# A change to a kernel

A Trainium2 kernel in Tile. Each change is traced through the code before it is run; then its result is given, and at the end why.

## The inputs

From the reference program:

~~~python
D_MODEL = 1024
BATCH = 1
SEQ = 1024
DEPTH = 2
GRID_W = 64
CTX_LEN = 256
N_EVEN = (DEPTH + 1) // 2
N_ODD = DEPTH // 2
D_FF = -(-8 * D_MODEL // (3 * 256)) * 256
RMS_EPS = 1e-6
FOURIER_CH = D_MODEL // 2
FOURIER_GROUPS = 4
FOURIER_GDIM = FOURIER_CH // FOURIER_GROUPS
HY_CH = D_MODEL - FOURIER_CH
HY_ORDER = 2
HY_SHORT = 3
HY_BANDS = 16
HY_EMB = 1 + 2 * HY_BANDS
HY_FILTER_HID = 64
HY_FAST_DECAY = 0.3
HY_SLOW_DECAY = 1.5
HY_DECAY_TARGET = 1e-2
AB_IN = FOURIER_CH + (HY_ORDER + 1) * HY_CH
NA_HEADS = 16
NA_HEAD_DIM = D_MODEL // NA_HEADS
NA_KH_MAX = 8
NA_KW = 16
NA_QCOLS = NA_KW
NA_KCOLS = 2 * NA_KW
kernel_name = "hybrid_fnet_hyena_natten_dit"
_drawn_inputs = setup_inputs
def setup_inputs(seed: int = 0) -> dict:
    key = jax.random.key(seed)
    ks = jax.random.split(key, 26)
    D = D_MODEL
    def nrm(k, shape, s):
        return jax.random.normal(k, shape, jnp.float32) * s
    return {
        "x": nrm(ks[0], (BATCH, SEQ, D), 1.0),
        "c": nrm(ks[1], (BATCH, D), 1.0),
        "ctx": nrm(ks[2], (BATCH, CTX_LEN, D), 1.0),
        "c_ctx": nrm(ks[3], (D,), 1.0),
        "ada_w": nrm(ks[4], (DEPTH, D, 6 * D), 0.5 * D ** -0.5),
        "ada_b": nrm(ks[5], (DEPTH, 6 * D), 0.02),
        "norm1_g": 1.0 + nrm(ks[6], (DEPTH, D), 0.02),
        "norm2_g": 1.0 + nrm(ks[7], (DEPTH, D), 0.02),
        "ffn_w_gate": nrm(ks[8], (DEPTH, D, D_FF), D ** -0.5),
        "ffn_w_up": nrm(ks[9], (DEPTH, D, D_FF), D ** -0.5),
        "ffn_w_down": nrm(ks[10], (DEPTH, D_FF, D), D_FF ** -0.5),
        "ab_w_in": nrm(ks[11], (N_EVEN, D, AB_IN), D ** -0.5),
        "ab_w_out": nrm(ks[12], (N_EVEN, FOURIER_CH + HY_CH, D), D ** -0.5),
        "hy_conv_w": nrm(ks[13], (N_EVEN, HY_SHORT, (HY_ORDER + 1) * HY_CH), HY_SHORT ** -0.5),
        "hy_conv_b": nrm(ks[14], (N_EVEN, (HY_ORDER + 1) * HY_CH), 0.02),
        "hy_f_w1": nrm(ks[15], (N_EVEN, HY_EMB, HY_FILTER_HID), HY_EMB ** -0.5),
        "hy_f_b1": nrm(ks[16], (N_EVEN, HY_FILTER_HID), 0.02),
        "hy_f_freq": 1.0 + nrm(ks[17], (N_EVEN, HY_FILTER_HID), 0.02),
        "hy_f_w2": nrm(ks[18], (N_EVEN, HY_FILTER_HID, HY_FILTER_HID), HY_FILTER_HID ** -0.5),
        "hy_f_b2": nrm(ks[19], (N_EVEN, HY_FILTER_HID), 0.02),
        "hy_f_w3": nrm(ks[20], (N_EVEN, HY_FILTER_HID, 2 * HY_ORDER * HY_CH), HY_FILTER_HID ** -0.5),
        "hy_bias": nrm(ks[21], (N_EVEN, HY_ORDER, HY_CH), 0.5),
        "na_w_qkv": nrm(ks[22], (N_ODD, D, 3 * D), D ** -0.5),
        "na_w_out": nrm(ks[23], (N_ODD, D, D), D ** -0.5),
        "na_rpb": nrm(ks[24], (N_ODD, NA_HEADS, 2 * NA_KH_MAX - 1, 2 * NA_KW - 1), 0.1),
        "final_g": 1.0 + nrm(ks[25], (D,), 0.02),
    }
def setup_inputs(seed=0):
    import zlib
    import numpy as np
    out = dict(_drawn_inputs(seed))
    spreads = {}
    factors = {'norm1_g': 8.0,
     'norm2_g': 6.653,
     'hy_conv_b': 8.0,
     'hy_f_w1': 3.333,
     'hy_f_b1': 8.0,
     'hy_f_freq': 8.0,
     'hy_f_w2': 2.947,
     'hy_f_b2': 8.0,
     'hy_f_w3': 3.165,
     'na_rpb': 8.0,
     'final_g': 2.813}
    for name, (base, spread) in spreads.items():
        noise = np.random.default_rng([zlib.crc32(name.encode()), seed]).standard_normal(out[name].shape)
        drawn = base * np.exp(spread * noise) if base else spread * noise
        out[name] = __import__('jax').numpy.asarray(drawn.astype(out[name].dtype))
    for name, factor in factors.items():
        out[name] = (out[name] * factor).astype(out[name].dtype)
    return out
~~~

## The kernel

This version passes the check below. Parts that the changes do not touch are left out, as marked.

~~~python
import math
from contextlib import ExitStack, nullcontext
import numpy as np
import concourse.bass as bass
import concourse.tile as tile
from concourse import mybir
from concourse.masks import make_identity
F32 = mybir.dt.float32
F32R = mybir.dt.float32r
F16 = mybir.dt.float16
AF = mybir.ActivationFunctionType
ALU = mybir.AluOpType
AX = mybir.AxisListType.X
MUL, ADD, SUB, MAX, MIN = ALU.mult, ALU.add, ALU.subtract, ALU.max, ALU.min
P = 128
D = 1024
KB = D // P
# ... lines 18 to 46 left out
def _blk(m):
    kk, n = m.shape
    return m.reshape(kk // P, P, n).transpose(1, 0, 2)
def hyena_consts(L):
    f = np.float32
    H = L // 2
    nb = H // P
# ... lines 54 to 69 left out
    wa = win[ia].reshape(nb, P, HC)
    wb = win[ib].reshape(nb, P, HC)
# ... lines 72 to 96 left out
    def fwd(mats, by_freq):
        out = np.zeros((4, nb, P, 2, nb, P), np.float16)
        for i, m in enumerate(mats):
            for j, part in enumerate(_parts16(m)):
                b = part.reshape(nb, P, nb, P)
                out[i, :, :, j] = b.transpose(2, 1, 0, 3) if by_freq else b
        return out.reshape(4, nb, P, 2 * nb * P)
# ... lines 104 to 116 left out
    for i, m in enumerate(ff):
        for j, part in enumerate(_parts16(m.reshape(nb, P, 2, H // 2))):
# ... lines 119 to 121 left out
    out["ff"] = fold.reshape(4, 2, P, 2 * H)
# ... lines 123 to 131 left out
    for e in (0, 1):
        for j, part in enumerate(_parts16(vf[2 * e][:Q])):
            vfe[:, :, e, j] = part.reshape(nq, P, nb, P).transpose(2, 1, 0, 3)
        for j, part in enumerate(_parts16(vi[2 * e][:, :Q])):
            vie[e, :, :, j] = part.reshape(nb, P, Q)
        i, swap = (1, True) if e == 0 else (3, False)
        for j, part in enumerate(_parts16(halves(vf[i], swap))):
            vfo[:, :, e, j] = part.reshape(nb, P, nb, P).transpose(2, 1, 0, 3)
        for j, part in enumerate(_parts16(halves(vi[i].T, swap).T)):
            vio[:, e, :, :, j] = part.reshape(nb, P, 2, Q).transpose(2, 0, 1, 3)
    vie = vie.reshape(2, 2, nq, P, 2, Q).transpose(1, 3, 0, 2, 4, 5)
    vio = vio[:, ::-1].transpose(0, 3, 1, 2, 4, 5)
    out.update(vfe=vfe.reshape(nb, P, 2 * H), vfo=vfo.reshape(nb, P, 4 * H),
               vke=vie.reshape(2, P, 4 * H), vko=vio.reshape(2, P, 8 * H))
    for k, v in (("vje", vie), ("vjo", vio)):
        out[k] = v.reshape(v.shape[:-1] + (2, P)).transpose(5, 0, 1, 2, 3, 4, 6).reshape(2, 2, P, -1)
# ... lines 148 to 150 left out
    nb = H // P
# ... lines 152 to 156 left out
def make_consts():
# ... lines 158 to 170 left out
    for i, m in enumerate((c, s)):
        for j, part in enumerate(_hilo(m)):
            fc[i, :, j] = part.reshape(4, P, 512)
# ... lines 174 to 216 left out
class Builder:
# ... lines 218 to 226 left out
        self.pko = ent(tc.tile_pool(name="pk", bufs=4))
        self.pw = ent(tc.tile_pool(name="pw", bufs=2))
        self.pp = ent(tc.tile_pool(name="pp", bufs=6, space=bass.MemoryType.PSUM))
        self.pq = ent(tc.tile_pool(name="pq", bufs=2, space=bass.MemoryType.PSUM))
# ... lines 231 to 234 left out
        self.held = False
# ... lines 236 to 254 left out
        self.tk = (getattr(self, "tk", 0) + 1) % 8
# ... lines 256 to 259 left out
        return self.pko.tile([P, w], dt, tag="tk", name=self.nm("tk"))
    def PS(self):
        self.pk = (self.pk + 1) % self.banks
        return self.PQ() if self.pk >= 6 else self.pp.tile([P, 512], F32, tag="ps", name=self.nm("ps"))
    def PP(self):
        return self.pp.tile([P, 512], F32, tag="ps", name=self.nm("ps"))
    def PQ(self):
        return self.pq.tile([P, 512], F32, tag="pq", name=self.nm("pq"))
    def W(self, tag, name, dt=F32, w=1024):
        return self.pw.tile([P, w], dt, tag=tag, name=self.nm(name), bufs=4 if tag == "ws" else 2)
    def C(self, w, dt=F32, p=P):
        return self.cp.tile([p, w], dt, name=self.nm("c"), tag=self.nm("ct"))
    def DR(self, shape):
        return self.dr.tile(shape, F32, name=self.nm("d"), tag=self.nm("dt"))
    def ld(self, out, in_):
        self.last_ld = self.nc.sync.dma_start(out, in_).ins
# ... lines 276 to 280 left out
        if self.taps is not None and name in self.taps:
# ... lines 282 to 284 left out
    def mm(self, o, l, r, st, sp):
        self.last_mm = self.nc.tensor.matmul(o, l, r, start=st, stop=sp).ins
# ... lines 287 to 291 left out
    def pair2(self, tags=("wh", "wl")):
        return [self.W(g, n, F32R) for g, n in zip(tags, ("wh", "wl"))]
    def shifted(self, tag, name, w=1024):
        return self.W(tag, name, F32R, SLOT)[:, SHIFT:SHIFT + w]
    def pair1(self):
        return self.shifted("wh", "wh"), self.shifted("wl", "wl")
    def pair3(self):
        self.p3 = (self.p3 + 1) % 4
        tags = ("ws", "ws") if self.p3 % 2 == 0 else ("wh", "wl")
        return [self.shifted(g, n) for g, n in zip(tags, ("wh", "wl"))]
    def weights(self, src, w=1024, cut=False, keep=None, wide=False, load=None, sums=None):
        st = self.S4() if wide else self.W("ws", "ws")
# ... lines 304 to 307 left out
        (load or self.ld)(st.rearrange("p (n k) -> p n k", n=cut) if cut else st[:, :w], src)
# ... lines 309 to 312 left out
    def mat(self, w, dt=F32R):
        self.mk ^= 1
        return self.W(("wh", "wl")[self.mk], "mat", dt, w)
    def cmat(self, w, src, view=None, small=False, shift=False):
# ... lines 317 to 321 left out
        st = self.W("ws", "cs", F16, w)
# ... lines 323 to 330 left out
    def cmat2(self, src, shift=False):
        st = self.W("ws", "cs", F16, 2048)
        self.ld(st, src)
        out = []
        for j in (0, 1):
# ... lines 336 to 341 left out
            out.append(m)
        return out
    def cast(self, w, src):
        self.mj = (self.mj + 1) % 4
        m = self.W(("wh", "ws", "wl", "ws")[self.mj], "mat", F32R, w)
# ... lines 347 to 357 left out
    def lin(self, wh, wl, off, ks, x, pcs, view=lambda x: x):
        acc = {pc: self.PS() for pc in pcs}
        n = len(ks)
        for i, kb in enumerate(ks):
            sl = slice(off + i * P, off + (i + 1) * P)
            for w, part in ((wh, 0), (wh, 1), (wl, 0)):
                for pc in pcs:
                    self.mm(acc[pc][:, :WID[pc]], w[:, sl], view(x.ap(part, kb, pc)),
                            i == 0 and w is wh and part == 0, i == n - 1 and w is wl)
        return acc
    def new_act(self, pcs=PCS, wide=True, blocks=range(KB)):
        act = Act()
        for pc in (0, 1):
            for b in blocks if pc in pcs else ():
                if wide:
                    t = self.S4(F32R)
                    act.put(0, b, pc, t[:, :512])
                    act.put(1, b, pc, t[:, 512:])
                else:
                    act.put(0, b, pc, self.S2(F32R))
                    act.put(1, b, pc, self.S2(F32R))
        if 2 in pcs:
            bl = list(blocks)
            for i in range(0, len(bl), 2):
                for part in (0, 1):
                    t = self.S2(F32R)
                    for j in range(2):
                        act.put(part, bl[i + j], 2, t[:, j * 256:(j + 1) * 256])
        return act
    def new_act16(self, pc, b):
        act = Act()
        w = WID[pc]
        t = self.S4(F16, 2048) if pc < 2 else self.S2(F16, 1024)
        for k in range(4):
            act.put(k % 2, b + k // 2, pc, t[:, k * w:k * w + w])
        return act
    def setup(self):
        nc, a = self.nc, self.a
        self.ident = self.C(P)
        make_identity(nc, self.ident)
        self.ones = self.C(P)
        nc.vector.memset(self.ones, 1.0)
        self.eps = self.C(1)
        nc.vector.memset(self.eps, EPS)
        self.mask = self.C(4)
        self.gs = self.C(40)
        self.ada = {(l, c): self.C(48) for l in (0, 1) for c in (0, 1)}
        self.adab = self.C(96)
    def setup_late(self):
        a = self.a
        self.ld(self.mask, a["mask"])
        self.ld(self.gs, a["gs"])
# ... lines 410 to 416 stand in the diff
        def columns(m, ps):
            col = self.PS()
            for j in (0, 1):
                row = self.G()
                nc.vector.tensor_copy(row[0:2, :], ps[j][0:2, :])
                for k in range(4):
                    nb = 4 * j + k
                    with self.follow(last):
                        self.mm(col[:, 2 * nb:2 * nb + 2], row[0:2, k * P:(k + 1) * P], self.ident[0:2, 0:2], True, True)
            sl = slice(m * 8, m * 8 + 8)
            for c in (0, 1):
                t = self.ada[(0, c)]
                nc.vector.tensor_tensor(t[:, sl], col[:, 0:16].rearrange("p (n c) -> p c n", c=2)[:, c],
                                        self.adab[:, sl], ADD)
                if m == 1:
                    nc.vector.scalar_tensor_tensor(t[:, sl], t[:, sl], 1.0, self.gs[:, 0:8], op0=ADD, op1=MUL)
        ps = {}
        for m in (1, 0):
            ps[m] = [self.PP(), self.PP()]
            for kb in range(KB):
                w = self.W("ws", "ws") if m == 0 and kb > KB - 3 else self.S4()
                self.ldr(w, a["ada_k"][m, kb])
                for j in (0, 1):
                    last = nc.tensor.matmul(ps[m][j][0:2, :], cond[:, 2 * kb:2 * kb + 2], w[:, j * 512:(j + 1) * 512],
                                            start=kb == 0, stop=kb == KB - 1).ins
                yield
        for m in (1, 0):
            columns(m, ps[m])
    def load_cond(self, conds=(0, 1), wide=True, act=True):
        self.cond = []
        for nme in [("c", "c_ctx")[i] for i in conds]:
            t = self.S4() if wide else None
            t = [t[:, :512], t[:, 512:]] if wide else [self.S2(), self.S2()]
            for j, x in enumerate(t):
                self.ld(x, self.a[nme][:, j * 512:(j + 1) * 512].partition_broadcast(P))
                if act:
                    self.nc.scalar.activation(x, x, AF.Silu)
            self.cond.append(t)
    def ada_group(self, l, m, conds, where):
        nc, a = self.nc, self.a
        def load(nb):
            if where == "ws":
                t = self.W("ws", "ws")
                self.ld(t, a["ada_w"][l, nb])
                return [t[:, :512], t[:, 512:]]
            t = self.mat(1024, F32) if where == "mat" else self.S4()
            (self.ld if where == "mat" else self.ldr)(t, a["ada_w"][l, nb])
            return [t[:, :512], t[:, 512:]]
        ahead = l == 0 and m < 5
        ready = [load(m * 8)] if ahead else []
        for nb in range(m * 8, m * 8 + 8):
            if not ahead or nb < m * 8 + 7:
                ready.append(load(nb + len(ready)))
            self.ada_block(l, nb, ready.pop(0), conds)
            yield
        self.ada_done(l, m, conds)
    def ada_block(self, l, nb, st, conds):
        for c in reversed(conds):
            half = self.pt.tile([P, 2], F32, tag="ah", name=self.nm("ah"))
            init = self.adab[:, l * 48 + nb:l * 48 + nb + 1]
            for j in (0, 1):
                o = st[j] if c == 0 else self.T()
                to = self.ada[(l, c)][:, nb:nb + 1] if j else half[:, 0:1]
                self.nc.vector.tensor_tensor_reduce(o, st[j], self.cond[c][j], 1.0, init, MUL, ADD, to)
                init = to
    def ada_done(self, l, m, conds):
        sl = slice(m * 8, m * 8 + 8)
        for c in conds:
            t = self.ada[(l, c)]
            if m in (1, 4):
                g = (0 if m == 1 else 2) + l
                self.nc.vector.scalar_tensor_tensor(t[:, sl], t[:, sl], 1.0, self.gs[:, g * 8:g * 8 + 8],
                                                    op0=ADD, op1=MUL)
    def ada_stream(self, groups, n):
        blocks = [(l, m, m * 8 + k, conds) for l, m, conds in groups for k in range(8)]
        def step(b, st):
            l, m, nb, conds = b
            self.ada_block(l, nb, [st[:, :512], st[:, 512:]], conds)
            if nb % 8 == 7:
                self.ada_done(l, m, conds)
        own = [self.S4() for _ in range(3)]
        for k in range(0, n, 3):
            with self.follow(self.last_hi):
                for t, b in zip(own, blocks[k:k + 3]):
                    self.lda(t, self.a["ada_w"][b[0], b[2]])
            yield
            with self.follow(self.last_lo):
                for t, b in zip(own, blocks[k:k + 3]):
                    step(b, t)
            yield
        for k, b in enumerate(blocks[n:]):
            t = own[k % 3]
            with self.follow(self.last_ldr):
# ... lines 510 to 515 stand in the diff
        for m in ms:
            yield from self.ada_group(0, m, (0, 1), where)
    def ada_col(self, l, pc, m, b):
        return self.ada[(l, 1 if pc == 2 else 0)][:, m * 8 + b:m * 8 + b + 1]
    def square(self, x, b, pc):
        nc = self.nc
        w = WID[pc]
        t = self.TK()
        nc.scalar.activation(t[:, :w], x, AF.Square)
        if pc not in self.sq:
            self.sq[pc] = [t[:, :w]]
        else:
            acc = self.sq[pc][0]
            nc.vector.tensor_tensor(acc, acc, t[:, :w], ADD)
    def rms_begin(self, pc, accs=None, c0=0):
        return self.rms_root(*self.rms_sum(pc, accs, c0))
    def rms_sum(self, pc, accs=None, c0=0):
        n = WID[pc] // P
        accs = accs or self.sq.pop(pc)
        ps = self.PS() if self.banks == 8 else self.PQ()
        for j in range(n):
            sl = slice(c0 + j * P, c0 + (j + 1) * P)
            for i, acc in enumerate(accs):
                self.mm(ps[:, 2 * j:2 * j + 1], acc[:, sl], self.ones[:, 0:1], i == 0, i == len(accs) - 1)
        return ps, n
    def rms_root(self, ps, n):
        nc = self.nc
        c = self.pt.tile([P, 16], F32, tag="st", name=self.nm("st"))
        nc.scalar.activation(c[:, :n], ps[:, :2 * n].rearrange("p (n k) -> p n k", k=2)[:, :, 0], AF.Sqrt,
                             scale=1.0 / D, bias=self.eps)
        self.last_rec = nc.vector.reciprocal(c[:, :n], c[:, :n]).ins
        return c
    def rms_end(self, pc, c, copy=True):
        nc = self.nc
        w = WID[pc]
        t = self.T()
        for j in range(w // P):
            self.last_mul = nc.scalar.mul(t[:, j * P:(j + 1) * P], self.ident, c[:, j:j + 1]).ins
        ps = self.PS() if self.banks == 8 else self.PQ()
        self.mm(ps[:, :w], self.ones, t[:, :w], True, True)
        if copy:
            nc.scalar.copy(t[:, :w], ps[:, :w])
            return t
        return ps
    def rms(self, pcs):
        cs = [self.rms_begin(pc) for pc in pcs]
        return [self.rms_end(pc, c) for pc, c in zip(pcs, cs)]
    def norm_block(self, x, b, pc, l, m, act, r):
# ... lines 564 to 575 left out
    def first_norm(self, u):
# ... lines 577 to 584 left out
        sq = self.C(10)
# ... lines 586 to 593 left out
        nc.scalar.activation(sq, sq, AF.Sqrt, scale=1.0 / D, bias=self.eps)
# ... lines 595 to 601 left out
        for pc in PCS:
# ... lines 603 to 605 left out
            for b in range(KB):
# ... lines 607 to 609 left out
                if pc < 2:
                    u.t.update(self.new_act(pcs=(pc,), blocks=(b,)).t)
# ... lines 612 to 622 left out
    def filter_mlp(self):
# ... lines 624 to 630 left out
        vec = self.C(3)
# ... lines 632 to 663 left out
        self.alt = self.C(6, F32R)
        self.ldr(self.alt, a["sgn"][:, 512:518])
        self.skip = self.C(8)
# ... lines 667 to 669 left out
    def filter_raw(self, sq, raws, os=(0, 1)):
        nc, a = self.nc, self.a
        nb = 4 if sq == "l" else 1
# ... lines 673 to 677 left out
        ws, todo = [], [(b, s) for b in range(nb) for s in (0, 1)]
        def load():
            if todo:
                ws.append(self.S2())
                self.ld(ws[-1], a["win_" + sq][todo.pop(0)])
# ... lines 683 to 690 left out
        load()
        yield
        for b in range(nb):
            for s, lh in ((0, self.ta[sq]), (1, self.tb[sq])):
                w = ws.pop(0)
                load()
# ... lines 697 to 713 left out
    def filter_sum(self, sq, o, raw):
        nc, a = self.nc, self.a
        nb = 4 if sq == "l" else 1
# ... lines 717 to 740 left out
        if sq == "l":
            tp = self.PP()
# ... lines 743 to 748 left out
        nrm, rn, kap = self.C(4), self.C(4), self.C(4)
# ... lines 750 to 821 left out
    def spectrum_l(self, o, raw, tot):
# ... lines 823 to 851 left out
        def operands():
            for i in classes:
# ... lines 854 to 859 left out
                for p in (0, 1):
                    mt = self.cast2(a["ff_l"][i, p])
                    for k in (0, 1):
                        if i % 2 == 0:
                            if p == 0:
                                even.append(sums(i, k))
# ... lines 866 to 879 left out
        ready = [next(ops), next(ops)]
        yield
        for i in classes:
            cls, eo = i % 2, i // 2
            kept = []
            for p in (0, 1):
# ... lines 886 to 888 left out
                for k in (0, 1):
                    xh, xl, mt = ready.pop(0)
# ... lines 891 to 896 left out
                    ready.append(next(ops, None))
# ... lines 898 to 907 left out
                for f in (0, 1):
# ... lines 909 to 912 left out
                    if cls == 0 or p == 0:
                        t = self.S2()
                        nc.scalar.copy(t, accs[f])
                        kept.append(t)
# ... lines 917 to 943 left out
    def in_proj(self, u, norm, fill, four, conv):
        nc, a = self.nc, self.a
        self.cw = self.C(48)
        self.ld(self.cw, a["conv"])
        self.cws = self.C(48)
# ... lines 949 to 957 left out
        def filled(i):
            todo = [g for g, n in fill for _ in range(n[min(i, len(n) - 1)])]
            if i > 7:
                todo.append(four)
            if i == 14:
                todo.append(conv)
# ... lines 964 to 983 left out
        for pc in PCS:
            accs = [self.PS(), self.PS()]
            for kb in range(KB):
                next(norm, None)
                for r, (wh, wl) in enumerate(pairs):
                    for w, part in ((wh, 0), (wh, 1), (wl, 0)):
                        self.mm(accs[r][:, :WID[pc]], w[:, kb * P:kb * P + P], u.ap(part, kb, pc),
                                kb == 0 and w is wh and part == 0, kb == KB - 1 and w is wl)
# ... lines 992 to 997 left out
        for i, nb in enumerate(order[2:], 2):
            wh, wl = self.weights(a["w_in"][nb])
            acc = {pc: self.PS() for pc in PCS}
            for kb in range(KB):
                for w, part in ((wh, 0), (wh, 1), (wl, 0)):
                    for pc in PCS:
                        self.mm(acc[pc][:, :WID[pc]], w[:, kb * P:kb * P + P], u.ap(part, kb, pc),
                                kb == 0 and w is wh and part == 0, kb == KB - 1 and w is wl)
                next(work, None)
                if i == 2 and kb == 3:
# ... lines 1008 to 1053 left out
    def forward_c(self, o):
# ... lines 1055 to 1057 left out
        PS = self.PS if o == 0 else self.PQ
        if o == 0:
            ms = [self.S2(F32R), self.S2(F32R)]
            for i in range(4):
                self.ldr(ms[i // 2][:, i % 2 * 256:i % 2 * 256 + 256], a["vf_c"][i, 0])
        for j in (0, 1):
# ... lines 1064 to 1068 left out
            tr.append((hi, lo))
        yield
        for cls in (0, 1):
            spec = []
            for i in (cls, 2 + cls):
                xh, xl = tr[(i + i // 2) % 2]
                mt = ms[i // 2][:, i % 2 * 256:i % 2 * 256 + 256] if o == 0 else self.cmat(256, a["vf_c"][i, 0])
# ... lines 1076 to 1079 left out
                spec.append(ps)
# ... lines 1081 to 1119 left out
    def parts(self, after=None):
# ... lines 1121 to 1129 left out
    def turned(self):
        nc = self.nc
        self.tr = []
        for j in range(8):
# ... lines 1134 to 1139 left out
            self.tr.append((hi, lo))
            yield
    def gate_rows(self, pc):
        self.xrow, self.xrev = [], []
        for cb in range(4):
# ... lines 1145 to 1150 left out
            self.xrow.append(x)
            self.xrev.append(r)
# ... lines 1153 to 1201 left out
    def inverse_first(self, ahead):
# ... lines 1203 to 1205 left out
        for j in (0, 1):
            c = []
            for r in (0, 1):
# ... lines 1209 to 1224 left out
                c.append((self.T(), self.T()))
# ... lines 1226 to 1240 left out
            def sums(x0, x1, y0, y1, op, t, ka, kb):
# ... lines 1242 to 1245 left out
                for src, k in ((t, ka), (x0, kb)):
# ... lines 1247 to 1253 left out
    def inverse_last(self, y, fl):
        nc, a = self.nc, self.a
        V = nc.vector
        C, x, late = [], [], []
# ... lines 1258 to 1265 left out
        for r in (0, 1):
            acc = [self.PS() for _ in range(4)]
            first = set()
            ms = self.cmat2(a["vke_l"][r], True)
            for e, m in enumerate(ms):
# ... lines 1271 to 1279 left out
            ms = [self.cmat2(a["vko_l"][r, :, c:c + 2048], True) for c in (0, 2048)]
            if r:
                for cb in range(4):
                    x.append(self.S4())
# ... lines 1284 to 1286 left out
            for cb in range(4):
                for e, i in ((0, 3), (1, 1)):
                    for h, m in enumerate(ms[e]):
# ... lines 1290 to 1297 left out
                if r == 0:
                    V.tensor_tensor(rv, A, B, SUB)
                    C.append(t)
                    continue
                V.tensor_tensor(rv, B, A, SUB)
                y.t.update(self.new_act(pcs=(0, 1), wide=False, blocks=(4 + cb,)).t)
                v = self.T()
                V.tensor_tensor(v, C[cb], t, ADD)
                V.tensor_tensor(C[cb], C[cb], t, SUB)
# ... lines 1307 to 1309 left out
        for cb in range(4):
            V.tensor_tensor(C[cb], C[cb], x[cb][:, 512:], MUL)
            self.split(C[cb], y.ap(0, 4 + cb, 1), y.ap(1, 4 + cb, 1))
    def inverse_c(self, o, y):
# ... lines 1314 to 1319 left out
        ms = {}
        for part, fi, i in mats:
            ms[i] = self.cmat(512, a["vi_c"][0, i, :, 0:1], lambda t: t.rearrange("p (f c) -> p f c", c=512), False, True)
        for cb in range(4):
            for part, fi, i in mats:
                yh, yl = (q[:, cb * P:(cb + 1) * P] for q in Y[(0, i, 0) if i < 2 else (1, i - 2, 0)])
                m = ms[i]
# ... lines 1327 to 1355 left out
    def folded(self, p0, p1, H, q, qn, po_eng):
# ... lines 1357 to 1370 left out
        for k, (src, w) in enumerate(((pe, H), (po, H), (pm, P))):
            hi, lo = [t[:, k * P:k * P + P] for t in both] if both else (self.S2(F32R, w), self.S2(F32R, w))
            self.split(src[:, :w], hi, lo)
            prs.append((hi, lo))
        return prs
    def channels(self, prs, cg, nb, PS):
        outs = []
        both = [self.S2(F32R), self.S2(F32R)] if nb == 1 else None
        for k, (src, off, nbk) in enumerate(((prs[0], 0, nb), (prs[1], 128, nb), (prs[2], 0, 1))):
# ... lines 1380 to 1393 left out
            outs.append((dh, dl))
        return outs
    def fourier_load(self, sq):
# ... lines 1397 to 1401 left out
        return cg, cgf, self.C(4), self.C(4), self.C(4)
# ... lines 1403 to 1442 left out
    def fourier_l(self, y):
# ... lines 1444 to 1462 left out
        for g in range(4):
            ae, ao, am = ops.pop(g)
            ye, yo = self.PP(), self.PP()
# ... lines 1466 to 1490 left out
            y.t.update(self.new_act(pcs=(0, 1), wide=g < 2, blocks=(g,)).t)
# ... lines 1492 to 1494 left out
    def fourier_c(self, y):
# ... lines 1496 to 1504 left out
        for k in range(7):
            if k >= 3:
# ... lines 1507 to 1509 left out
                ps = got.pop(k - 3)
                self.fourier_out(ps[:, 0:128], ps[:, 128:256], raw, P, self.T)
                raws.append(raw)
            if 0 <= k - 2 < 4:
                ae, ao, am = opd.pop(k - 2)
# ... lines 1515 to 1520 left out
            if 0 <= k - 1 < 4:
                opd[k - 1] = self.channels(prs.pop(k - 1), cg, 1, self.PS)
# ... lines 1523 to 1533 left out
    def out_proj(self, wname, y, groups, h, l, m, after, fill, ada):
# ... lines 1535 to 1538 left out
        ready = []
        def fetch():
            next(ada, None)
            if todo:
                g, k, nb = todo.pop(0)
                if k < 2:
                    ready.append(self.weights(a[wname][nb:nb + 2, :, k * 512:k * 512 + 512].rearrange("n p k -> p n k"),
                                              1024, 2))
                else:
                    ready.append(self.weights(a[wname][nb]))
# ... lines 1549 to 1554 left out
        for g, pcs in enumerate(groups):
            if g == 0:
                accs, begun = {}, set()
                for k, nb0 in ((0, 0), (0, 2), (1, 0), (1, 2)):
                    wh, wl = ready.pop(0)
# ... lines 1560 to 1582 left out
            for nb in range(0 if g else 4, KB):
                wh, wl = ready.pop(0)
# ... lines 1585 to 1591 left out
            for _ in ada:
# ... lines 1593 to 1626 left out
    def scale_x(self, l, m):
        nc = self.nc
        ad = self.ada[(l, 0)]
        t, r = self.C(2), self.C(2)
# ... lines 1631 to 1650 left out
    def scale_u_begin(self):
        nc = self.nc
        t = self.cw[:, 20:28]
        for c in (0, 1):
            for j in (0, 1):
                nc.vector.tensor_reduce(t[:, 2 * j + c:2 * j + c + 1], self.ada[(1, c)][:, j * 8:j * 8 + 8], axis=AX, op=MAX,
# ... lines 1657 to 1659 left out
    def scale_u(self, t):
# ... lines 1661 to 1666 left out
        for c in (0, 1):
            ad = self.ada[(1, c)][:, :16]
# ... lines 1669 to 1679 left out
    def weights16(self, src, s):
        st = self.W("ws", "ws")
# ... lines 1682 to 1686 left out
    def scale_w(self, key, groups):
# ... lines 1688 to 1691 left out
        for j, k in enumerate(groups):
            t = self.C(2)
# ... lines 1694 to 1706 left out
    def wino_second(self, h, l, m, r):
        nc = self.nc
        dsh = self.C(4)
        ad = self.ada[(l, 0)]
        nc.vector.tensor_tensor(dsh, ad[:, m * 8 + 4:m * 8 + 8], ad[:, m * 8:m * 8 + 4], SUB)
        def out(key, j, src):
            hi, lo = self.pair((key, j), l == 1 or len(self.X) < 17)
            nc.scalar.copy(hi, src)
            los.append(nc.vector.tensor_tensor(lo, src, self.raw_part(hi), SUB).ins)
# ... lines 1716 to 1724 left out
        for j in range(4):
            t11, t21 = self.raw.pop(j), self.raw.pop(j + 4)
# ... lines 1727 to 1730 left out
            ts.append([t11, t12, None, t21])
# ... lines 1732 to 1768 left out
    def bound(self, src, col):
        with self.follow(self.last_hi):
            self.nc.scalar.activation(self.junk, src, AF.Abs, accum_out=col)
    def hl(self):
        self.mk ^= 1
        return self.W(("wh", "wl")[self.mk], "hl", F16, 2048)
    def wino_weights(self, src, done=None, half=None, key=None):
        nc = self.nc
        st = []
        if half is not None:
            for x in src:
                for c in (0, 512):
                    st.append(half())
                    self.ld(st[-1], x[:, c:c + 512])
            a11, a12, a21, a22 = st
        else:
            for x in src:
                st.append(self.W("ws", "ws"))
# ... lines 1787 to 1794 left out
        elif done is None:
            wh = self.W("wh", "wh", F32R)
            wl = self.W("wl", "wl", F32R)
# ... lines 1798 to 1866 left out
    def ffn(self, l, u, h, hs, second, after, keep=None, begun={}):
# ... lines 1868 to 1893 left out
        else:
            wsums = self.C(4 * NFB)
# ... lines 1896 to 1920 left out
        if l == 0:
            sums2 = self.wsc["next"] = self.C(4 * NFB)
# ... lines 1923 to 1956 left out
        for i in range(NFB // 2):
# ... lines 1958 to 2016 left out
            for k, t in ks:
                sums(k, t)
                if l == 0:
# ... lines 2020 to 2022 left out
                    hidden.append((k, x))
            if i == 0 and u is not None:
                with self.follow(self.last_hi):
                    for t in self.cond:
# ... lines 2027 to 2035 left out
        ad = self.ada[(l, 0)][:, 40:48]
        nc.vector.tensor_scalar(ad, ad, inv[:, 0:1], inv[:, 1:2], op0=MUL, op1=MUL)
        if l == 0:
            nc.vector.tensor_scalar(ad, ad, self.wsc[(0, 1)][1], None, op0=MUL)
            ad = self.ada[(0, 1)][:, 40:48]
            nc.vector.tensor_scalar(ad, ad, inv[:, 0:1], inv[:, 2:3], op0=MUL, op1=MUL)
        self.down(l, bops, sops, hidc, hs, h, todo, after, keep, dsc)
    def down(self, l, bops, sops, hidc, hs, h, todo, after, keep, ds):
# ... lines 2044 to 2047 left out
        def operands(asrc, bsrc, own, last):
# ... lines 2049 to 2053 left out
            f = self.S4() if own < 2 else self.W("ws", "ws")
# ... lines 2055 to 2099 left out
        sets = [[self.PP() for _ in range(4)], [self.PP(), self.PP(), self.PQ(), self.PQ()]]
# ... lines 2101 to 2113 left out
        ready, mark = [], (None, None, None)
        for p, (ak, bk, r, pc, final) in enumerate(seq):
            acc = sets[p % 2]
            late = []
            for i in range(n2):
# ... lines 2119 to 2122 left out
                ops = ready.pop(0) if ready else fetch(p, i)
# ... lines 2124 to 2130 left out
                if p == 6 and i >= n2 - (4 if l else 3):
                    late.append((i, ops))
# ... lines 2133 to 2139 left out
            if p < 6:
                ready = [fetch(p + 1, i) for i in (0, 1)]
# ... lines 2142 to 2164 left out
        if l == 0:
            done = (x for g in (done, after(1)) for x in g)
            acc = [self.PP() for _ in range(4)]
            for kb in range(NFB):
                if kb in (1, 3, 5, 7, 9, 13, 17):
                    hook()
                if kb in (4, 8, 12, 16):
                    load_h((kb // 2 - 2, kb // 2 - 1), 2)
                t = self.S2(F16, 1024)
                f = t[:, 512:].bitcast(F32)
                with self.follow(self.last_ldr):
                    self.ldr(f, hidc[kb // 2][:, kb % 2])
                with self.follow(self.last_hi), self.follow(self.last_lo):
                    self.split_scaled(f, t, ds[:, 2:3])
                f = self.W("ws", "ws") if kb % 5 < 4 else self.S4()
                with self.follow(mark[0]), self.follow(mark[1]), self.follow(mark[2]):
                    self.ld(f.rearrange("p (r k) -> p r k", r=2), w[kb].rearrange("r p k -> p r k"))
                    wh, wl = self.split_scaled(f, self.hl(), ds[:, 0:1])
                for nb in range(KB):
                    o = acc[nb // 2][:, nb % 2 * 256:nb % 2 * 256 + 256]
                    with self.follow(end):
                        for k, (x, c) in enumerate(((wh, 0), (wh, 256), (wl, 0))):
                            m = nc.tensor.matmul(o, x[:, nb * P:(nb + 1) * P], t[:, c:c + 256],
                                                 start=kb == 0 and k == 0 and nb % 2 == 0,
                                                 stop=kb == NFB - 1 and k == 2, skip_group_check=True)
# ... lines 2190 to 2197 left out
    def values(self, u):
        nc, a = self.nc, self.a
        self.vd = self.DR([10 * P, D])
        mx = self.C(20)
        for tbs in ((0, 1, 2, 3), (4, 5, 6, 7, 8, 9)):
            for ch in range(2):
                acc = {tb: self.PS() for tb in tbs}
                for kp in range(4):
                    wh, wl = self.weights16(a["wv"][ch, kp], self.wsc["v"][0])
                    with self.follow(self.end if kp == 0 else None):
                        for tb in tbs:
                            pc, off = (2, (tb - 8) * P) if tb >= 8 else (tb // 4, (tb % 4) * P)
                            for j in (0, 1):
                                kb = 2 * kp + j
                                xh, xl = (u.ap(p, kb, pc)[:, off:off + P] for p in (0, 1))
                                h, lo = (w[:, j * 512:(j + 1) * 512] for w in (wh, wl))
                                self.mm(acc[tb], xh, h, kb == 0, False)
                                self.mm(acc[tb], xh, lo, False, False)
                                self.mm(acc[tb], xl, h, False, kb == KB - 1)
# ... lines 2217 to 2223 left out
        m1, m2 = self.C(1), self.C(1)
        self.vs, self.vsi = self.C(1), self.C(1)
# ... lines 2226 to 2237 left out
    def attn_prep(self, pr, u):
# ... lines 2239 to 2242 left out
        def lin(wh, wl, pc, acc, view=lambda x: x):
            acc[pc] = self.PQ()
            for kb in range(KB):
                for w, part in ((wh, 0), (wh, 1), (wl, 0)):
                    self.mm(acc[pc][:, :WID[pc]], w[:, kb * P:(kb + 1) * P], view(u.ap(part, kb, pc)),
                            kb == 0 and w is wh and part == 0, kb == KB - 1 and w is wl)
# ... lines 2249 to 2253 left out
        def value():
            c = len(filled)
            filled.append(c)
# ... lines 2257 to 2266 left out
            blocks = lambda x, w, b0, k: x[:, b0 * w:(b0 + k) * w].rearrange("p (b c) -> p b c", c=w)
            t = vt[c]
            nc.gpsimd.memset(blocks(t, 65, 0, n)[:, :, 64:65], 1.0)
            nc.scalar.activation(blocks(t, 65, 0, n)[:, :, :64], blocks(st, 64, 0, n), AF.Copy, scale=self.vs)
            for b0, k, lo in self.low_parts(vt, c):
                nc.vector.scalar_tensor_tensor(blocks(lo, 64, 0, k), blocks(st, 64, b0, k), self.vs,
                                               blocks(t, 65, b0, k)[:, :, :64], op0=MUL, op1=SUB)
# ... lines 2274 to 2319 left out
    def attention(self, u, fill):
        self.prep = {}
        self.held = True
# ... lines 2323 to 2328 left out
        load = (x for pr in range(8) for x in self.attn_load(pr))
        items, done = [], 0
        ahead = 1
        for k in range(64 + ahead):
            it = next(load, None)
            if it is not None:
                items.append(it)
# ... lines 2336 to 2351 left out
    def attn_item(self, head, hd, hf, c0, qs, kk, kc, vt, osb, out, cross):
# ... lines 2353 to 2356 left out
        if c0:
            t = self.W("ws", "bias", F32, 768)
# ... lines 2359 to 2370 left out
        for i in (0, 1):
# ... lines 2372 to 2377 left out
            loc.append(ps)
# ... lines 2379 to 2391 left out
        if cross:
            turns.pop(1)
# ... lines 2394 to 2410 left out
        for i in (0, 1):
            c = c0 + i
            ops = []
            for g in range(3):
                ops.append((pts[1 + i], g, c, 2 * (hf + g) + hd))
            for j in range(2):
                ops.append((pts[0], 2 * i + j, 4, 2 * j + hd))
# ... lines 2418 to 2443 left out
    def load_x(self, pc):
# ... lines 2445 to 2451 left out
                self.ld(t, a["ctx_t"][i])
                tiles += [t[:, :256], t[:, 256:]]
            return tiles
        tiles = []
        for b in range(KB):
            if pc == 0 and b % 2 == 0:
                w = self.S4()
            t = self.S2() if pc else w[:, b % 2 * 512:b % 2 * 512 + 512]
            self.ld(t, a["x_t"][b][:, pc * 512:pc * 512 + 512])
            tiles.append(t)
        return tiles
    def run(self):
        nc, a = self.nc, self.a
        self.setup()
        raws = {sq: ({}, {}) for sq in ("l", "c")}
        def weave(main, *others):
            for _ in main:
                for g, n in others:
                    for _ in range(n):
                        next(g, None)
        def drain(g):
            for _ in g:
                pass
        u = Act()
        ng = self.first_norm(u)
        mlp = self.filter_mlp()
        ada1 = self.ada_first()
        self.held = True
        next(ada1)
        next(mlp)
        self.setup_late()
        next(ng)
        next(mlp)
        drain(mlp)
        drain(ada1)
        next(ng)
        def filters():
            gens = [self.filter_raw("l", raws["l"], (o,)) for o in (0, 1)]
            next(gens[0])
            yield
            for o in (0, 1):
                tot = self.filter_sum("l", o, raws["l"][o])
                for k, _ in enumerate(gens[o]):
                    if k > 1 and k % 2 == 0:
                        next(tot)
                    yield
                for k, _ in enumerate(self.spectrum_l(o, raws["l"][o], tot)):
                    if o == 0 and k == 5:
# ... lines 2500 to 2506 stand in the diff
        y = Act()
        def four():
            y.t.update(self.new_act(pcs=(2,), blocks=range(4)).t)
            yield from self.fourier_c(y)
        def conv():
            yield from self.forward_c(0)
            yield from self.inverse_c(0, None)
            y.t.update(self.new_act(pcs=(2,), blocks=range(4, 8)).t)
            yield from self.forward_c(1)
            yield from self.inverse_c(1, y)
        fc, cc = four(), conv()
        self.in_proj(u, ng, ((long, (1, 2, 4, 5, 5, 5, 5, 5, 6, 0)), (filt, (0,) * 9 + (3, 3, 3, 3, 2)),
                             (ada, (0,) * 5 + (1, 1, 2, 1, 2, 1, 2, 1, 2, 1, 2))), fc, cc)
        self.held = False
        for i in range(8):
            self.tap(f"u{i}", u.ap(0, i, 0))
        drain(long)
        drain(ada)
        late = self.late_groups((4,), "s4")
        for g in (filt, fc):
            for _ in g:
                pass
        self.banks = 6
        self.xt, self.sums_due = {}, None
        for _ in self.turned():
            pass
        for k, (fb, cls) in enumerate(((0, 1), (0, 0), (1, 1), (1, 0), (2, 1), (3, 1), (2, 0), (3, 0))):
            for _ in self.unit(0, fb, cls):
                pass
            if k % 4 == 0:
                self.gate_rows(k // 4)
            self.turn_x(k)
            if k in (0, 1, 6):
                next(cc)
        self.parts()
        units = [self.unit(1, fb, cls, self.PQ if k % 4 == 3 else None, k in (2, 3))
                 for k, (fb, cls) in enumerate(((0, 1), (1, 1), (2, 1), (0, 0), (1, 0), (3, 1), (2, 0), (3, 0)))]
        for _ in range(2):
            next(cc)
        for _ in self.inverse_first(units[:4]):
            pass
        for k, g in enumerate(units):
            for _ in g:
                pass
            if k + 4 < 8:
                next(units[k + 4])
        self.parts()
        for i, _ in enumerate(self.inverse_last(y, self.fourier_l(y))):
# ... lines 2555 to 2573 left out
        def after1(pcs):
            spill(h, hs0, pcs)
            if 2 in pcs:
# ... lines 2577 to 2583 left out
                rest.append(rs[1])
            else:
                drain(first)
                rest.append(self.rms((1,))[0])
        def first_row():
            yield from self.wino_first(h, 0, 3, rest.pop())
# ... lines 2590 to 2629 left out
        ad = self.ada[(1, 0)]
        nc.vector.tensor_scalar(ad[:, 40:48], ad[:, 40:48], self.wsc[(1, 1)][1], None, op0=MUL)
        h2, o, h4 = Act(), Act(), Act()
        def load_o(b, pcs, load=None):
            for part in (0, 1):
# ... lines 2635 to 2638 left out
                for pc in pcs:
                    (load or self.ldr)(o.ap(part, b, pc).bitcast(F32), self.od[b][part][:, pc * 512:pc * 512 + 512])
# ... lines 2641 to 2650 left out
        def first_part(pc):
            for nb in range(KB):
                with self.follow(self.last_mul if pc and nb > 1 else None):
                    wh, wl = self.weights(a["w_out2"][nb, :, :768], 768, load=None if pc else self.ldr)
# ... lines 2655 to 2657 left out
                for kb in range(6):
                    if pc == 0 and nb == 0:
                        load_o(kb, (0,), self.ld)
                        yield 1
                    if pc == 0 and nb == 4 + kb // 3:
                        load_o(kb, (1,), self.ld)
                    if kb == 2:
# ... lines 2665 to 2668 left out
                    for w, part in ((wh, 0), (wh, 1), (wl, 0)):
                        self.mm(acc, w[:, kb * P:(kb + 1) * P], by_row(o.ap(part, kb, pc)),
                                kb == 0 and w is wh and part == 0, kb == 5 and w is wl)
# ... lines 2672 to 2704 left out
                (self.ldr if pc == 0 or b0 % 4 else self.ld)(
                    self.out[b0:b0 + n, :, OFF[pc]:OFF[pc] + w].rearrange("b p t -> p b t"),
                    t.rearrange("p (b t) -> p b t", b=n))
                if pc or b0 % 2:
                    yield
        def after4(pc):
            if pc == 0:
                c = self.rms_begin(0)
                yield
                yield from scale_out(0, self.rms_end(0, c))
                return
            c0 = (pc - 3) * 256
            sq = self.TK()
            nc.scalar.activation(sq[:, c0:c0 + 256], h4.ap(0, KB - 1, pc), AF.Square)
            c = self.rms_begin(pc, [self.sq[1][0], sq], c0)
            if pc == 3:
                yield from scale_out(pc, self.rms_end(pc, c, False))
                return
            r = self.rms_end(pc, c, False)
            yield
            y = r[:, :256].rearrange("p (b t) -> p b t", b=1).to_broadcast([P, 2, 256])
            ts = [t[:, j:j + 512] for t in (self.S4(), self.S4()) for j in (0, 512)]
            for b in range(KB):
                j = b % 2
                mul = nc.scalar.mul(ts[b // 2][:, j * 256:j * 256 + 256], h4.ap(0, b, pc), self.gs[:, 32 + b:33 + b]).ins
            for b in range(0, KB, 2):
                x = ts[b // 2].rearrange("p (b t) -> p b t", b=2)
                nc.vector.tensor_tensor(x, x, y, MUL)
                with self.follow(mul):
                    (self.ld if b % 4 else self.lda)(
                        self.out[b:b + 2, :, OFF[pc]:OFF[pc] + 256].rearrange("b p t -> p b t"), x)
        begun = {(0, 0): self.wino_begin(1, 0, 0, self.G)}
        c = self.rms_begin(1)
        begun[(0, 1)] = self.wino_begin(1, 0, 1, self.TK)
        r1 = self.rms_end(1, c)
        for m, x in enumerate(early):
            begun[(0, m)].w.update(x)
            begun[(0, m)].whole = True
        begun[(1, 0)] = self.wino_begin(1, 1, 0, self.G, self.TK)
        begun[(1, 1)] = self.wino_begin(1, 1, 1, self.TK, self.S2)
        begun[(2, 0)] = self.wino_begin(1, 2, 0, self.G, self.S2)
        self.ffn(1, None, h4, hs1, self.wino_second(h2, 1, 3, r1), after4, begun=begun)
def host_layout(i):
    f = {k: np.asarray(v) for k, v in i.items()}
    o = {}
    o["x_t"] = f["x"][0].T.reshape(KB, P, LAT)
    o["ctx_t"] = f["ctx"][0].T.reshape(4, 2, P, CTX).transpose(0, 2, 1, 3).reshape(4, P, 512)
    o["x_row"] = np.concatenate([f["x"][0], f["ctx"][0]]).reshape(10, P, D)
# ... lines 2753 to 2758 stand in the diff
    gs = np.concatenate([f["norm1_g"].reshape(16, P), f["norm2_g"].reshape(16, P), f["final_g"].reshape(8, P)])
    o["gs"] = gs.T
    def wblk(w):
        k, n = w.shape
        return w.reshape(k // P, P, n // P, P).transpose(2, 1, 0, 3).reshape(n // P, P, k)
    o["w_in"] = wblk(f["ab_w_in"][0])
    o["w_out"] = wblk(f["ab_w_out"][0])
    o["w_out2"] = wblk(f["na_w_out"][0])
    o["gate"] = np.stack([wblk(f["ffn_w_gate"][l]) for l in range(2)])
    o["up"] = np.stack([wblk(f["ffn_w_up"][l]) for l in range(2)])
    o["down"] = f["ffn_w_down"].reshape(2, NFB, P, 2, 512).transpose(0, 1, 3, 2, 4)
    qkv = f["na_w_qkv"][0]
    o["wq"] = wblk(qkv[:, :D])
    o["wk"] = wblk(qkv[:, D:2 * D])
    o["wv"] = qkv[:, 2 * D:].reshape(4, 2, P, 2, 512).transpose(3, 0, 2, 1, 4).reshape(2, 4, P, 1024)
    w1, w2 = f["hy_f_w1"][0], f["hy_f_w2"][0]
    z1 = np.zeros((66, P), np.float32)
    z1[:33, :64], z1[33:, 64:] = w1, w1
    z2 = np.zeros((P, P), np.float32)
    z2[:64, :64], z2[64:, 64:] = w2, w2
    o["w1f"], o["w2f"] = z1, z2
    o["mlpv"] = np.stack([np.tile(f[k][0], 2) for k in ("hy_f_b1", "hy_f_b2", "hy_f_freq")], axis=1)
    o["w3"] = np.concatenate([f["hy_f_w3"][0]] * 2, axis=0)
    cw = np.concatenate([f["hy_conv_w"][0], f["hy_conv_b"]], axis=0)
    o["conv"] = cw.reshape(4, 12, P).transpose(2, 0, 1).reshape(P, 48)
    o["skip"] = f["hy_bias"][0].reshape(8, P).T
    o["skiprow"] = f["hy_bias"][0].reshape(2, HC)
    rpb = f["na_rpb"][0]
    bias = np.full((16, 2, 4, P, 384), NEG, np.float32)
    for hf in range(2):
        for r in range(8):
            row = 8 * hf + r
            rs = min(max(row - 4, 0), 8)
            for c in range(4):
                for w in range(16):
                    qc = 16 * c + w
                    ws = min(max(qc - 8, 0), 48)
                    for kr in range(rs, rs + 8):
                        c0 = (kr - 4 * hf) * 32 + ws - KSTART[c]
                        dc = ws - qc + 15
                        bias[:, hf, c, r * 16 + w, c0:c0 + 16] = rpb[:, kr - row + 7, dc:dc + 16]
    o["bias"] = bias
    return {k: _f32(v) for k, v in o.items()}
def kernel(**inputs):
    import concourse.bacc as _bacc
    from concourse.bass_utils import run_bass_kernel_spmd as _run
    arrays = {**host_layout(inputs), **make_consts()}
    nc = _bacc.Bacc("TRN2", target_bir_lowering=False, num_devices=1, dynamic_dma_scratch_size=2048)
# ... lines 2807 to 2817 left out
    return np.ascontiguousarray(got.reshape(D, LAT).T).reshape(1, LAT, D)
~~~

## The check

Each version is built for the chip and then run in the instruction-level simulator with its race detector on. The run must end, and the outputs must be finite and agree with the reference within bounds. A version can fail by a data race, a semaphore race, a deadlock, NaN or inf, wrong values, a read of memory that it has not written, or a refusal by the build. The simulator fills memory that was never written with NaN and refuses most reads of bytes that still belong to an earlier tile. Tile gives a tile its slot at its first write; tiles of one tag take their slots in the order in which the code first writes them, while other ready work may be reordered; a deadlock over slots is found when the kernel is built.

## Change 1, to the kernel above

~~~diff
--- before.py
+++ after.py
@@ -410,7 +410,7 @@
         self.ld(self.adab, a["ada_b"])
     def ada_first(self):
         nc, a = self.nc, self.a
-        cond = self.C(16)
+        cond = self.condc = self.C(16)
         self.ld(cond, a["cond"])
         nc.scalar.activation(cond, cond, AF.Silu)
         yield
@@ -510,6 +510,25 @@
                 self.ldr(t, self.a["ada_w"][b[0], b[2]])
             with self.follow(self.last_lo):
                 step(b, t)
+            yield
+    def column_groups(self, ms):
+        nc, a = self.nc, self.a
+        blocks = [m * 8 + k for m in ms for k in range(8)]
+        ready = []
+        def load(nb):
+            t = self.W("ws", "ws")
+            self.ld(t, a["ada_c"][nb - 16])
+            ready.append(t)
+        load(blocks[0])
+        for k, nb in enumerate(blocks):
+            if k + 1 < len(blocks):
+                load(blocks[k + 1])
+            w = ready.pop(0)
+            col = self.PS()
+            for kb in range(KB):
+                self.mm(col[:, 0:2], w[:, kb * P:kb * P + P], self.condc[:, 2 * kb:2 * kb + 2], kb == 0, kb == KB - 1)
+            for c in (0, 1):
+                nc.vector.tensor_tensor(self.ada[(0, c)][:, nb:nb + 1], col[:, c:c + 1], self.adab[:, nb:nb + 1], ADD)
             yield
     def late_groups(self, ms, where):
         self.load_cond(wide=where == "s4")
@@ -2500,7 +2519,7 @@
                         next(gens[1])
                     yield
         long = filters()
-        ada = self.late_groups((2, 3), "ws")
+        ada = self.column_groups((2, 3))
         filt = (x for o in (0, 1) for g in (self.filter_raw("c", raws["c"], (o,)), self.spectrum_c(o, raws["c"][o]))
                 for x in g)
         self.Y = {}
@@ -2753,6 +2772,7 @@
     o["c"] = f["c"].reshape(1, D)
     o["c_ctx"] = f["c_ctx"].reshape(1, D)
     o["ada_k"] = f["ada_w"][0, :, :2 * D].reshape(KB, P, 2, D).transpose(2, 0, 1, 3)
+    o["ada_c"] = f["ada_w"][0, :, 2 * D:4 * D].reshape(KB, P, 16, P).transpose(2, 1, 0, 3).reshape(16, P, D)
     o["cond"] = np.stack([f["c"].reshape(KB, P), f["c_ctx"].reshape(KB, P)], axis=1).transpose(2, 0, 1).reshape(P, 16)
     o["ada_w"] = f["ada_w"].transpose(0, 2, 1).reshape(2, 48, P, D)
     o["ada_b"] = f["ada_b"].reshape(96, P).T
~~~

### Trace

1. The diff, hunk by hunk.
 - `ada_first`: the [128,16] F32 constant tile gets a second name, `self.condc`.
 - `column_groups` (new): one "ws" tile per block, a DMA from `ada_c`, one `self.PS()` bank per block, eight matmuls, two vector adds into `self.ada[(0, c)]`.
 - `run`: `ada` becomes `column_groups((2, 3))` in place of `late_groups((2, 3), "ws")`. This removes a `load_cond(wide=False)`, the per-block T() scratch, the "ah" halves and the reduces on that path.
 - `host_layout`: a new array `ada_c` of 16 × 128 × 1024.

2. Is `condc` written before it is read, and is it the activated vector? `ada_first` does `self.ld(cond, a["cond"])` and then one in-place `Silu`. `run` calls `next(ada1)` and later `drain(ada1)`, all before `in_proj`. `self.C` gives each tile its own tag, so no later tile takes that slot. The Silu is applied once, and the new generator only reads. Closed by `drain(ada1)`.

3. Is the host layout right? `f["ada_w"][0, :, 2 * D:4 * D]` is [1024, 2048]. `reshape(KB, P, 16, P)` indexes [kb, p, n, j], and `transpose(2, 1, 0, 3)` gives [n, p, kb, j]. Row n, partition p, column kb*128+j therefore holds w[kb*128+p, 2048+n*128+j]. The slice `w[:, kb * P:kb * P + P]` is thus K = p by M = j, a legal stationary operand whose contraction runs over the input channel.

4. Does the moving operand match? `cond` stacks to (KB, 2, P), and `transpose(2, 0, 1)` gives (P, KB, 2), so column 2*kb+c is input block kb of condition c. `self.condc[:, 2 * kb:2 * kb + 2]` is [128, 2]. The product is [128 output channels, 2], and `col[:, c:c + 1]` is condition c. In `ada_first`, c = 0 is likewise `c` and c = 1 is `c_ctx`.

5. Block indices by hand. `blocks` is 16..31. First trip: nb = 16 loads `ada_c[0]`, prefetches `ada_c[1]`, and writes ada column 16. Middle: k = 7, nb = 23 prefetches nb = 24, index 8. Last: k = 15, nb = 31, index 15, with no prefetch. The row n = nb-16 holds weight columns from 2048+128n = 128*nb, which agrees. `adab` column l*48+nb with l = 0 is `nb:nb + 1`. All stay inside 48 and 96 columns.

6. Was a finishing step lost? `ada_done` acts only for `m in (1, 4)`. Groups 2 and 3 took no `1 + scale` there, so a plain bias add is the whole result. Both conditions are written, as `(0, 1)` was before.

7. Operand rules. The matmul is F32 by F32 into an F32 bank with two columns and 128 output partitions. The vector add has one PSUM input and one SBUF input with an SBUF output. The Trainium skill's PSUM page allows VectorE at most one tensor input from PSUM, and that holds here. Both inputs start at partition 0.

8. Accumulation flags. `kb == 0` starts and `kb == KB - 1` stops, in a bank taken by `PS()` for this block alone. No other group shares it, so the start clears nobody's written-bits. The two adds touch columns 0 and 1 only, both written.

9. Is `self.cond` now unset for a reader? The old path set it in `load_cond` during `in_proj`. The next user shown is `late_groups((4,), "s4")`, which begins with its own `self.load_cond(wide=where == "s4")`. The `ffn` loop `for t in self.cond` comes later still. The parts of `run` after `in_proj` that are left out (2555 to 2573 among them) cannot be read.

10. "ws" slots. There are four (`bufs=4 if tag == "ws"`). The old `load` with `where == "ws"` also kept one block ahead (`ahead = l == 0 and m < 5`), so two were live at the moment of use and one across a yield. The new code is the same, except that at nb = 23 it prefetches block 24 across the group boundary, where the old one held none. That is still two at peak. No added slot is needed at the peak, and each w is released by its own eight matmuls.

11. Yield count. The fill for `ada` is five zeros and then 1,1,2,1,2,1,2,1,2,1,2, which is 16. The generator yields 16 times. `drain(ada)` then closes it before `self.banks = 6`, so columns 16 to 31 are issued before any printed later reader.

12. PSUM, the real novelty: the old path took no bank, the new one takes 16 from `PS()`. Is the rotation shifted afterwards? With `banks` at 8, sixteen extra calls leave `pk` where it was. Inside `in_proj` the phase does shift.

13. Can the shift deadlock? Each nb holds three `acc` tiles over eight kb trips while `next(work, None)` runs fillers. With accs at pk 6, 7, 0 both "pq" slots are held until the block is evacuated, and a sixth filler request in that same block would again ask for pk 6. That col would wait for `acc`. The remaining matmuls of `acc` need only wh, wl and u, already loaded, and ready work may pass the blocked tile, so the accumulation ends. Evacuation is in 1008 to 1053, which is left out, as is the bank use of `spectrum_l`. A cycle would need evacuation scratch ordered behind a spectrum tile stuck behind col. Nothing printed shows that chain, and it remains the open risk.

14. Does col itself hold a bank long? It is written and read within one `next`, never across a yield, and its add needs no new tile, since `ada` and `adab` are constants. So each extra bank is given back without waiting on any other filler.

15. `self.mm` moves `self.last_mm`. Any `follow` on it points to an earlier instruction in code order, so no backward edge arises from that alone. `last_ld` moves similarly with `self.ld`, as it did on the old path. The removed S2 and T tiles only lessen pressure, though their rotation code is partly left out.

16. Accuracy: full F32 products accumulate in F32 PSUM, the way `ada_first` already computes groups 0 and 1. Races: Tile orders the add after the stop matmul, and bank reuse after the adds.

17. Weighing. Layout, indices, flags and operand rules all close. The only candidate fault is a slot cycle over the "pq" banks during `in_proj`, possible but not shown. The riskiest new access is `self.mm(col[:, 0:2], ...)` in a rotating bank amid open accumulations, closed by the two adds that free it in the same trip. The forecast is a pass, with deadlock as the runner-up.

Verdict before the run: it passes the check (chance of passing: 71 in 100).

### Result

The version deadlocked.

~~~text
DeadlockException: Deadlock detected!
Tile tk_1106_4414 (needed by I-4415, InstDMACopy from kernel.py::275) is waiting for a slot of tag 'tk' of pool 'pk' (bufs=4); all of that tag's slots are held by tk_1003_4015, tk_1015_4056, tk_1037_4176, tk_981_3872.
Tile pq_911_3542 (needed by I-3543, InstMatmult from kernel.py::286) is waiting for a slot of tag 'pq' of pool 'pq' (bufs=2); all of that tag's slots are held by pq_880_3391, pq_881_3392.
Tile ws_992_3978 (needed by I-3981, InstDMACopy from kernel.py::275) is waiting for a slot of tag 'ws' of pool 'pw' (bufs=4); all of that tag's slots are held by ws_907_3514, ws_950_3721, ws_982_3892, ws_984_3914.
If the tiles on a line above must be live at the same time, raise bufs= for their tag or give some of them another tag.
  line 2833, in kernel: with tile.TileContext(nc, schedule_with_timeline_sim=True) as tc:
~~~

## Trying a fix

Step 13 found this fault: `pq_911_3542` waits while `pq_880_3391` and `pq_881_3392` hold both "pq" slots. The "ws" and "tk" waits likely follow from it. The sixteen `col = self.PS()` calls shift the rotation, so `col` needs a bank that leaves `self.pk` alone: `self.PP()`.

~~~diff
--- before.py
+++ after.py
@@ -525,5 +525,5 @@
                 load(blocks[k + 1])
             w = ready.pop(0)
-            col = self.PS()
+            col = self.PP()
             for kb in range(KB):
                 self.mm(col[:, 0:2], w[:, kb * P:kb * P + P], self.condc[:, 2 * kb:2 * kb + 2], kb == 0, kb == KB - 1)
~~~

`self.PP()` does not advance `self.pk`, so every older `PS()` caller returns to the pool it had before the change, and "pq" demand is the old one. The new risk is one more short-lived "ps" tile: it needs at most five of six live when `col` is first written. Three `acc` banks and two spectrum banks would fit, but left-out fillers may hold more. A pass is likelier than a "ps" deadlock. Chance of passing: 73 in 100.

The patched version passed the check.

The pass confirms that the bank source of `col` decides the case: with `self.PP()` the build finishes. It does not show which code owned the waiting tiles, and the "ws" and "tk" link rests on left-out lines. Step 13 named a slot cycle over "pq" only as a possibility, and the messages do not show that its `acc` tiles were the holders. The patch both keeps `col` off "pq" and stops its calls from shifting the other `PS()` users, so the pass does not tell which of the two effects closed the cycle. The patch cures the fault for the check, and the patched version was not run on a chip. It keeps the whole change and gives up only the two "pq" banks as places for `col`.

## Why change 1 failed

`PS` steps `self.pk` modulo `self.banks` and returns `self.PQ()` when `self.pk >= 6`, so at 8 banks two calls in eight land on tag "pq", which has `bufs=2`. Tiles of one tag are first written in code order, so a blocked "pq" request stops every later one. Before the change, `late_groups` with `ada_group` took no PSUM tile, so the other `PS()` users of `in_proj` kept a rotation that fitted.

On a chip. The build stops while the instructions are being ordered, so no program exists and nothing reaches a chip.

The trace in hindsight. Step 13 stopped short. It found the tag and a possible case, two "pq" slots held by `acc` and a later filler asking again, then, while keeping a slot cycle as the open risk, discounted it with "The remaining matmuls of `acc` need only wh, wl and u, already loaded". That follows one kind of holder only. Other `PS()` users run inside the same fills, and their tiles can hold "pq" too. Each `col` also needs a "ws" tile, from the tag that `weights` and `cmat2` use, so "ws" and "pq" can block each other.

Step 14's "each extra bank is given back without waiting on any other filler" covers release, not acquisition: a `col` on "pq" queues for its bank behind earlier "pq" tiles, and its `w` stays held meanwhile. Step 10 counted two live "ws" tiles without that wait.

Step 12 noted that "Inside `in_proj` the phase does shift", and step 13 followed that shift through one alignment only. `return self.PQ() if self.pk >= 6` beside `bufs=2`, with sixteen blocks, shows before the run that the sixteen calls add four "pq" tiles in all, whichever caller they fall to. `ada_first` takes the same job's accumulators with `self.PP()`, as the patched version now does for `col`.

To carry over. When a change adds calls to a rotating allocator inside interleaved generators, check which tag each call lands on, how the calls shift every other user's turn, and what the new tile's inputs hold while it queues for a slot.
